# A change to a kernel

A Trainium2 kernel in Tile. Each change is traced through the code before it is run; then its result is given, and at the end why.

## The inputs

From the reference program:

~~~python
D_MODEL = 1024
BATCH = 1
SEQ = 512
DEPTH = 1
D_MIX = D_MODEL
ATT_HEADS = 8
ATT_KV_HEADS = 2
ATT_HEAD_DIM = 64
WINDOW = 128
ATT_BLOCK = 128
GLA_HEADS = 4
GLA_DK = 64
GLA_DV = 128
GLA_GATE_RANK = 16
GLA_TAU = 16.0
GLA_CHUNK = 64
PEER_HEADS = 8
PEER_QDIM = 256
N_KEYS = 128
N_EXPERTS = N_KEYS * N_KEYS
PEER_TOPK = 16
PEER_BLOCK = 128
NORM_EPS = 1e-6
ATT_Q_W = ATT_HEADS * ATT_HEAD_DIM
ATT_KV_W = ATT_KV_HEADS * ATT_HEAD_DIM
GLA_QK_W = GLA_HEADS * GLA_DK
GLA_V_W = GLA_HEADS * GLA_DV
IN_SIZES = (ATT_Q_W, ATT_KV_W, ATT_KV_W, GLA_QK_W, GLA_QK_W, GLA_V_W, GLA_V_W, GLA_GATE_RANK)
IN_WIDTH = sum(IN_SIZES)
kernel_name = "hymba_swa_sink_gla_peer_adaln"
_drawn_inputs = setup_inputs
def setup_inputs(seed: int = 0) -> dict:
    key = jax.random.key(seed)
    ks = jax.random.split(key, 20)
    f32 = jnp.float32
    nrm = lambda k, shape, s: jax.random.normal(k, shape, f32) * s
    L = DEPTH
    return {
        "x": nrm(ks[0], (BATCH, SEQ, D_MODEL), 1.0),
        "c": nrm(ks[1], (BATCH, D_MODEL), 1.0),
        "w_ada": nrm(ks[2], (L, D_MODEL, 6 * D_MODEL), 0.5 * D_MODEL ** -0.5),
        "b_ada": nrm(ks[3], (L, 6 * D_MODEL), 0.02),
        "norm1_w": 1.0 + nrm(ks[4], (L, D_MODEL), 0.02),
        "w_in": nrm(ks[5], (L, D_MODEL, IN_WIDTH), D_MODEL ** -0.5),
        "attn_sinks": nrm(ks[6], (L, ATT_HEADS), 0.5),
        "gla_gate_up": nrm(ks[7], (L, GLA_GATE_RANK, GLA_QK_W), GLA_GATE_RANK ** -0.5),
        "gla_gate_bias": nrm(ks[8], (L, GLA_QK_W), 0.1),
        "gla_norm_w": 1.0 + nrm(ks[9], (L, GLA_DV), 0.02),
        "w_out": nrm(ks[10], (L, D_MIX, D_MODEL), D_MIX ** -0.5),
        "norm2_w": 1.0 + nrm(ks[11], (L, D_MODEL), 0.02),
        "peer_wq": nrm(ks[12], (L, D_MODEL, PEER_HEADS * PEER_QDIM), D_MODEL ** -0.5),
        "peer_subkeys": nrm(ks[13], (L, PEER_HEADS, 2, N_KEYS, PEER_QDIM // 2), (PEER_QDIM // 2) ** -0.5),
        "peer_u": nrm(ks[14], (L, N_EXPERTS, D_MODEL), D_MODEL ** -0.5),
        "peer_v": nrm(ks[15], (L, N_EXPERTS, D_MODEL), (PEER_HEADS * PEER_TOPK) ** -0.5),
        "final_norm_w": 1.0 + nrm(ks[16], (D_MODEL,), 0.02),
    }
def setup_inputs(seed=0):
    import zlib
    import numpy as np
    out = dict(_drawn_inputs(seed))
    spreads = {}
    factors = {'b_ada': 3.9,
     'norm1_w': 8.0,
     'attn_sinks': 180.879,
     'gla_gate_bias': 8.0,
     'gla_norm_w': 8.0,
     'norm2_w': 8.0,
     'peer_wq': 3.964,
     'peer_subkeys': 3.954,
     'peer_u': 4.394,
     'peer_v': 3.926,
     'final_norm_w': 24.939}
    for name, (base, spread) in spreads.items():
        noise = np.random.default_rng([zlib.crc32(name.encode()), seed]).standard_normal(out[name].shape)
        drawn = base * np.exp(spread * noise) if base else spread * noise
        out[name] = __import__('jax').numpy.asarray(drawn.astype(out[name].dtype))
    for name, factor in factors.items():
        out[name] = (out[name] * factor).astype(out[name].dtype)
    return out
~~~

## The kernel

This version passes the check below. Parts that the changes do not touch are left out, as marked.

~~~python
from contextlib import ExitStack, nullcontext
import concourse.bass as bass
import concourse.tile as tile
from concourse import mybir
from concourse._compat import with_exitstack
F32 = mybir.dt.float32
FR = mybir.dt.float32r
BF = mybir.dt.bfloat16
I32 = mybir.dt.int32
U32 = mybir.dt.uint32
AF = mybir.ActivationFunctionType
OP = mybir.AluOpType
AX = mybir.AxisListType
PSUM = bass.MemoryType.PSUM
P = 128
D = 1024
KD = 8
NT = 4
T = 512
# ... lines 20 to 23 left out
NL = 7
DENSE = (0, 1, 2)
# ... lines 26 to 40 left out
def peer_block_kernel(ctx: ExitStack, tc: tile.TileContext, a: dict, out: bass.AP):
    nc = tc.nc
    cp = ctx.enter_context(tc.tile_pool(name="cp", bufs=1, side="left"))
# ... lines 44 to 48 left out
    def raw(shape, name):
        return st.tile(shape, F32, tag="raw", bufs=3, name=name)
    def hilo(src, shape, name, lo_eng):
        pool, bufs = ring["hl"]
        hi = pool.tile(shape, FR, tag="hi", bufs=bufs, name=name + "h")
        lo = pool.tile(shape, FR, tag="lo", bufs=bufs, name=name + "l")
        nc.scalar.activation(hi, src, AF.Copy)
        lo_eng.tensor_tensor(lo, src, hi, OP.subtract)
        return hi, lo
    def mm3(acc, lh, ll, rh, rl, start, stop):
        nc.tensor.matmul(acc, lh, rh, start=start, stop=False)
        nc.tensor.matmul(acc, lh, rl, start=False, stop=False)
        return nc.tensor.matmul(acc, ll, rh, start=False, stop=stop)
    def bcast_load(t, src, n):
        return nc.sync.dma_start(t, bass.AP(tensor=src.tensor, offset=src.offset, ap=[[0, P], [1, n]]))
    def rstd_of(pool, ss, n, w, name, eng=None):
# ... lines 65 to 68 left out
        eng.tensor_scalar(m, ss, 1.0 / n, EPS, op0=OP.mult, op1=OP.add)
# ... lines 70 to 73 left out
        eng.tensor_scalar(t, t, -0.5, 1.5, op0=OP.mult, op1=OP.add)
# ... lines 75 to 81 left out
    iop = cp.tile([P, P], I32, name="iop")
    nc.gpsimd.iota(iop, pattern=[[1, P]], base=0, channel_multiplier=-1)
    ident = cp.tile([P, P], F32, name="ident")
    nc.vector.tensor_scalar(ident, iop, 0.0, None, op0=OP.is_equal)
    ion = cp.tile([P, P], F32, name="ion")
    nc.gpsimd.iota(ion, pattern=[[1, P]], base=0, channel_multiplier=0, allow_small_or_imprecise_dtypes=True)
    iob = cp.tile([P, 16], BF, name="iob")
    nc.vector.tensor_copy(iob, ion[:, :16])
    ones = cp.tile([P, P], F32, name="ones")
    nc.vector.memset(ones, 1.0)
# ... lines 92 to 95 left out
    scs = cp.tile([P, KD], F32, name="scs")
    x1d = dr.tile([NT, P, D], F32, name="x1d")
# ... lines 98 to 101 left out
    def bank(name, tag="m"):
        return banks["pool"].tile([P, 512], F32, tag=tag, bufs=BUFS[tag], name=name)
# ... lines 104 to 108 left out
    frG = frG_s.enter_context(tc.tile_pool(name="frG", bufs=1, side="right"))
    frT = frT_s.enter_context(tc.tile_pool(name="frT", bufs=1, side="right"))
    frA = frA_s.enter_context(tc.tile_pool(name="frA", bufs=1, side="right"))
    ring["hl"] = (frA, 3)
    qT = frT.tile([P, 4, T], F32, name="qT")
    kT = frT.tile([P, T], F32, name="kT")
    vN = frT.tile([P, NT, P], F32, name="vN")
    gate1b = frG.tile([P, D], F32, name="gate1b")
    la, gq, gk = [], [], []
    for i in range(2):
        for nm, lst in (("la", la), ("gq", gq), ("gk", gk)):
            lst.append(frG.tile([P, 2, 2, P], F32, tag="blk", bufs=6, name=f"{nm}{i}"))
    gv = [frG.tile([P, 512], F32, tag="gv", bufs=NT, name=f"gv{n}") for n in range(NT)]
    Eg = frG.tile([P, NL + 2, 512], F32, tag="Eg", bufs=1, name="Eg")
    gg = [Eg[:, n, :] for n in range(NT)]
    mixA = [frG.tile([P, 4, P], F32, tag="mixA", bufs=NT + 1, name=f"mixA{n}") for n in range(NT)]
    xn = list(zip(gv, gg))
    for n in range(NT):
        for q in range(2):
            nc.sync.dma_start(xn[n][q], a["x"][n * P:(n + 1) * P, q * 512:(q + 1) * 512])
    glrT = frA.tile([16, T], F32, name="glrT")
    gup = frA.tile([16, 256], F32, name="gup")
    am = frT.tile([P, 256], BF, name="am")
    nc.vector.memset(am, 0.0)
    identb = frT.tile([P, P], BF, name="identb")
    nc.vector.tensor_copy(identb, ident)
    nc.gpsimd.affine_select(am[:, :P], am[:, :P], pattern=[[1, P]], compare_op=OP.is_gt, fill=NEG,
# ... lines 136 to 159 stand in the diff
    S = [frG.tile([P, 2, P], F32, name=f"S{j}") for j in range(2)]
# ... lines 161 to 167 stand in the diff
        nc.scalar.activation(scs, cT, AF.Exp, scale=-1.0)
# ... lines 169 to 185 stand in the diff
            for q in range(2):
                qs = slice(q * 512, (q + 1) * 512)
                pb = pbank(f"gb{v}{q}")
                nc.tensor.matmul(pb, ones, acc[:, qs], start=True, stop=True)
                nc.vector.tensor_tensor(dst[:, qs], ba[:, qs], pb, OP.add)
        else:
            pb = bank(f"mt{v}") if pb is None else pb
            for i in range(KD):
                nc.tensor.matmul(pb[:, i:i + 1], acc[:, i * P:(i + 1) * P], ones[:, 0:1], start=True, stop=True)
            nc.vector.tensor_tensor(modT[:, v * 8:v * 8 + 8], pb[:, 0:8], badaT[:, v * 8:v * 8 + 8], OP.add)
            if v == 4:
                nc.vector.scalar_tensor_tensor(aT[:, 1, :], modT[:, v * 8:v * 8 + 8], 1.0, n2T, op0=OP.add, op1=OP.mult)
    hTh = frA.tile([P, KD, T], FR, name="hTh")
    hTl = frA.tile([P, KD, T], FR, name="hTl")
    wg = frA.tile([P, KD, 16], F32, name="wg")
    wgh = frA.tile([P, KD, 16], FR, name="wgh")
    wgl = frA.tile([P, KD, 16], FR, name="wgl")
    mtb = bank("mt")
    wraw = {}
    def fetch(src, g, w, name):
        wraw[name, g] = raw([P, KD, w], f"{name}{g}")
        nc.sync.dma_start(wraw[name, g], src)
    homes = ([qT[:, k, :] for k in range(4)] + [t.rearrange("p a b -> p (a b)") for t in mixA],
             [t.rearrange("p n j t -> p (n j t)") for i in range(2) for t in (la[i], gq[i], gk[i])]
             + [kT, vN.rearrange("p n t -> p (n t)")])
    def quarter_load(q):
        ws = homes[q % 2]
        if q % 2 == 0:
            for k in (0, 2):
                nc.sync.dma_start(qT[:, k:k + 2, :], a["w_mod"][q, :, k:k + 2, :])
        for k in range(0 if q % 2 else 4, KD):
            nc.sync.dma_start(ws[k], a["w_mod"][q, :, k, :])
    sums = {}
    def quarter_sum(q, ks):
        if q not in sums:
            sums[q] = frA.tile([P, D], F32, tag="m4", bufs=2, name=f"macc{q}")[:, :512]
        acc, ws = sums[q], homes[q % 2]
        for k in ks:
            if k == 0:
                nc.vector.tensor_scalar(acc, ws[k], scs[:, k:k + 1], None, op0=OP.mult)
            else:
                nc.vector.scalar_tensor_tensor(acc, ws[k], scs[:, k:k + 1], acc, op0=OP.mult, op1=OP.add)
    def quarter_columns(q):
        acc = sums.pop(q)
        for v in (1, 0):
            for i in range(2):
                o, e = v * 8 + 2 * q + i, v * 256 + i * P
                nc.tensor.matmul(mtb[:, o:o + 1], acc[:, e:e + P], ones[:, 0:1], start=True, stop=True)
    def quarter_rows(q):
        two = lambda t: t[:, 0:16].rearrange("p (v e) -> p v e", v=2)[:, :, 2 * q:2 * q + 2]
        nc.vector.tensor_tensor(two(modT), two(mtb), two(badaT), OP.add)
        nc.vector.scalar_tensor_tensor(aT[:, 0, 2 * q:2 * q + 2], modT[:, 8 + 2 * q:10 + 2 * q], 1.0,
                                       n1T[:, 2 * q:2 * q + 2], op0=OP.add, op1=OP.mult)
    dg = Eg[:, 6, :].rearrange("p (n t) -> p n t", n=NT)
    xts, h32s, rs, sss = {}, {}, [], []
    def square(n, q):
        if n % 2 == 0 and q == 0:
            sss.append(frA.tile([P, 2, 2], F32, tag="ss", bufs=2, name=f"ssa{n}"))
        nc.scalar.activation(Eg[:, 4 + q, :], xn[n][q], AF.Square, accum_out=sss[-1][:, n % 2, q:q + 1])
    def roots(eng):
        s = sss[-1]
        eng.tensor_tensor(s[:, :, 0], s[:, :, 0], s[:, :, 1], OP.add)
        rs.append(rstd_of(frA, s[:, :, 0], float(D), 2, f"ra{len(rs)}", eng))
    def xt_part(q, ns):
        if q not in xts:
            xts[q] = bank2(f"xt{q}")
        for i in range(2):
            e = (2 * q + i) % 4 * P
            for n in ns:
                nc.tensor.matmul(xts[q][:, i, n * P:(n + 1) * P], xn[n][q // 2][:, e:e + P], dg[:, n, :],
                                 start=True, stop=True)
    def h_row(k):
        src = xts[k // 2][:, k % 2, :]
        h32s[k] = frA.tile([P, T], F32, tag="h32", bufs=4, name=f"h32_{k}")
        for d in (hTh[:, k, :], h32s[k]):
            nc.scalar.activation(d, src, AF.Identity, bias=modT[:, k:k + 1], scale=aT[:, 0, k:k + 1])
        if k % 2:
            xts.pop(k // 2)
    def h_low(k):
        nc.vector.tensor_tensor(hTl[:, k, :], h32s.pop(k), hTh[:, k, :], OP.subtract)
# ... lines 266 to 276 stand in the diff
        ks = slice(4 * s, 4 * s + 4)
        nc.sync.dma_start(wraw["wi", g][:, ks, :], a["w_in"][g][:, ks, :])
    def first_products(k, accs):
        ops = []
        for g, s, p in accs:
            if g is None:
                ops.append((p, wgh[:, k, :], wgl[:, k, :]))
            else:
                h, l = w34[g, k // 4]
                ops.append((p, h[:, k % 4, s * P:(s + 1) * P], l[:, k % 4, s * P:(s + 1) * P]))
        jobs = [(p, h, hTh, k == 0, False) for p, h, l in ops]
        jobs[1:1] = [(ops[0][0], ops[0][2], hTh, False, False)]
        jobs += [(p, h, hTl, False, i == 0 and k == KD - 1) for i, (p, h, l) in enumerate(ops)]
        jobs += [(p, l, hTh, False, k == KD - 1) for p, h, l in ops[1:]]
        return [(lambda p=p, w=w, r=r, s=s, e=e: nc.tensor.matmul(p, w, r[:, k, :], start=s, stop=e))
                for p, w, r, s, e in jobs]
    def run(jobs):
        for j in jobs:
            j()
    with tc.manual_schedule(engines={mybir.EngineType.PE, mybir.EngineType.Activation, mybir.EngineType.DVE,
                                     mybir.EngineType.SP, mybir.EngineType.Pool}):
        quarter_load(0)
# ... lines 299 to 305 stand in the diff
            square(n, q)
        roots(nc.vector)
        for n in range(2):
            nc.vector.tensor_scalar(dg[:, n, :], ident, rs[0][:, n:n + 1], None, op0=OP.mult)
        for n, q in ((2, 0), (2, 1), (3, 0), (3, 1)):
            square(n, q)
        xt_part(0, (0, 1))
        roots(nc.gpsimd)
        for n in range(2, NT):
            nc.scalar.activation(dg[:, n, :], ident, AF.Copy, scale=rs[1][:, n - 2:n - 1])
# ... lines 316 to 328 stand in the diff
        A, B3, B4 = (None, 0, pg), [(3, s, p3[s]) for s in range(2)], [(4, s, p4[s]) for s in range(2)]
        quarter_columns(0)
        for q in range(4):
            k0, k1 = 2 * q, 2 * q + 1
# ... lines 333 to 391 stand in the diff
            fetch(src, g, w, name)
        r = wraw.pop((name, g))
        parts = []
        for s in range(2):
            parts.append(hilo(r[:, 4 * s:4 * s + 4, :], [P, 4, w], f"{name}{g}_{s}", engs[s]))
        return lambda k: (parts[k // 4][0][:, k % 4, :], parts[k // 4][1][:, k % 4, :])
    def evict(pt, dest, scale):
        if isinstance(dest, list):
            for i, d in enumerate(dest):
                nc.scalar.activation(d, pt[:, i * 256:(i + 1) * 256].rearrange("p (n t) -> p n t", n=2), AF.Copy,
                                     scale=scale)
        else:
            nc.scalar.activation(dest, pt, AF.Copy, scale=scale)
    def proj_T(g, dests, new_bank=pbank, scale=1.0):
        w = load_group(a["w_in"][g], g, 256, "wi", (nc.vector, nc.vector))
        for s in range(2):
# ... lines 408 to 413 left out
    def proj_N(g, dst, col):
        w = load_group(a["w_in"][g], g, 256, "wi", (nc.vector, nc.vector))
        for n in range(0, NT, 2):
            pt = pbank(f"pn{g}{n}").rearrange("p (a b) -> p a b", a=2)
            for s in range(2):
# ... lines 419 to 422 left out
                nc.scalar.activation(dst[n + s][:, col:col + 256], pt[:, s, :], AF.Copy)
    def decays():
        nc.scalar.activation(glrT, pg, AF.Copy)
        for j in range(2):
            pz = bank(f"pz{j}")
            nc.tensor.matmul(pz, gup[:, j * P:(j + 1) * P], glrT, start=True, stop=True)
            z = frA.tile([P, T], F32, tag="h32", bufs=4, name=f"z{j}")
            e = frA.tile([P, T], F32, tag="h32", bufs=4, name=f"e{j}")
# ... lines 431 to 434 left out
            for i in range(2):
                tsl = slice(i * 256, (i + 1) * 256)
                two = lambda t: t[:, tsl].rearrange("p (n t) -> p n t", n=2)
                nc.vector.scalar_tensor_tensor(la[i][:, :, j, :], two(z), 0.0, two(e), op0=OP.min, op1=OP.subtract)
    def attention(n):
        W = P if n == 0 else 256
        nh = W // P
        k0 = max(n - 1, 0) * P
        mask = am[:, 256 - W:]
        po = bank(f"po{n}", "po")
        for jj in range(2):
            sS = frT.tile([P, 4, W], F32, tag="sS", bufs=2, name=f"sS{n}{jj}")
            hs = slice(4 * jj, 4 * jj + 4)
            pa = [bank(f"sc{n}{jj}{s}").rearrange("p (j w) -> p j w", j=2) for s in range(2)]
            for s in range(2):
                nc.tensor.matmul(pa[s][:, :, :W], identb, mask[:, None, :].to_broadcast([P, 2, W]),
                                 start=True, stop=False)
            for j in range(2):
                for s in range(2):
                    r = slice(s * 64, s * 64 + 64)
                    nc.tensor.matmul(pa[s][:, j, :W], qT[r, 2 * jj + j, n * P:(n + 1) * P], kT[r, k0:k0 + W],
                                     start=False, stop=(j == 1))
            mx = frT.tile([P, 4], F32, tag="mx", bufs=2, name=f"mx{n}{jj}")
            nmx = frT.tile([P, 4], F32, tag="nmx", bufs=2, name=f"nmx{n}{jj}")
            Z = frT.tile([P, 4], F32, tag="Z", bufs=2, name=f"Z{n}{jj}")
            es = frT.tile([P, 4], F32, tag="es", bufs=2, name=f"es{n}{jj}")
            for s in range(2):
                nc.vector.tensor_reduce(mx[:, 2 * s:2 * s + 2], pa[s][:, :, :W], axis=AX.X, op=OP.max)
            nc.vector.tensor_tensor(mx, mx, sink[:, hs], OP.max)
            nc.vector.tensor_scalar(nmx, mx, -1.0, None, op0=OP.mult)
            for h in range(4):
                nc.scalar.activation(sS[:, h, :], pa[h // 2][:, h % 2, :W], AF.Exp, bias=nmx[:, h:h + 1], accum_out=Z[:, h:h + 1])
            nc.vector.tensor_tensor(es, sink[:, hs], mx, OP.subtract)
            nc.scalar.activation(es, es, AF.Exp)
            nc.vector.tensor_tensor(Z, Z, es, OP.add)
            nc.vector.reciprocal(Z, Z)
            for h in range(4):
                nc.vector.tensor_scalar(sS[:, h, :], sS[:, h, :], Z[:, h:h + 1], None, op0=OP.mult)
            per = 4 // nh
            for hp in range(0, 4, per):
                heads = (0, 2, 1, 3)[hp:hp + per]
                PT = frT.tile([P, per, nh, P], F32, tag="PT", bufs=2, name=f"PT{n}{jj}{hp}")
                pt = bank(f"pt{n}{jj}{hp}", "pt").rearrange("p (a b c) -> p a b c", a=per, b=nh)
                for i, h in enumerate(heads):
                    for b in range(nh):
                        nc.tensor.transpose(pt[:, i, b, :], sS[:, h, b * P:(b + 1) * P], ident)
                nc.scalar.activation(PT, pt, AF.Copy)
                for i0 in range(0, per, 2):
                    for b in range(nh):
                        for i in (i0, i0 + 1):
                            s, j = divmod(heads[i], 2)
# ... lines 486 to 488 left out
        nc.scalar.activation(mixA[n].rearrange("p a b -> p (a b)"), po, AF.Copy)
    def gla_prep(i):
        flat = lambda t: t.rearrange("p n j t -> p (n j t)")
        q, k = flat(gq[i]), flat(gk[i])
        b = frG.tile([P, 512], F32, tag="b", bufs=1, name=f"b{i}")
        for n in range(2):
            c2 = slice(n * 256, (n + 1) * 256)
            nc.vector.tensor_tensor_scan(b[:, c2], sm, flat(la[i])[:, c2], 0.0, op0=OP.mult, op1=OP.add)
        E = Eg
        grp = lambda t, w: t.rearrange("p (g w) -> p g w", w=w)
        for L in range(NL):
            m = 64 >> L
            bv = grp(b, 2 * m)
            nc.vector.tensor_tensor(grp(E[:, L, :], 2 * m), bv, bv[:, :, m - 1:m].to_broadcast([P, 256 // m, 2 * m]),
                                    OP.subtract)
        bv = grp(b, P)
        nc.vector.tensor_tensor(grp(E[:, NL, :], P), bv, bv[:, :, P - 1:P].to_broadcast([P, 4, P]), OP.subtract)
        nc.scalar.activation(E[:, :NL, :], E[:, :NL, :], AF.Abs)
        nc.scalar.activation(E[:, :NL + 1, :], E[:, :NL + 1, :], AF.Exp, scale=-1.0 / TAU)
        nc.scalar.activation(E[:, NL + 1, :], b, AF.Exp, scale=1.0 / TAU)
        for L in range(NL):
            m = 64 >> L
            ev = grp(E[:, L, :], 2 * m)
            nc.vector.tensor_tensor(ev[:, :, m:], ev[:, :, m:], grp(q, 2 * m)[:, :, m:], OP.mult)
            nc.vector.tensor_tensor(ev[:, :, :m], ev[:, :, :m], grp(k, 2 * m)[:, :, :m], OP.mult)
        kl = frG.tile([P, 512], F32, tag="kl", bufs=2, name=f"kl{i}")
        qe = frG.tile([P, 512], F32, tag="qe", bufs=2, name=f"qe{i}")
        el = frG.tile([P, 4], F32, tag="el", bufs=2, name=f"el{i}")
# ... lines 517 to 566 stand in the diff
            gsl = slice(h * P, (h + 1) * P)
            if n > 0:
                nc.tensor.matmul(go[:, gsl], qe[:, off + j * P:off + (j + 1) * P], S[j][:, s, :], start=True, stop=False)
            nc.tensor.matmul(go[:, gsl], at[:, 2 * s + j], gv[n][:, gsl], start=(n == 0), stop=True)
        if n < NT - 1:
            pk = bank(f"pk{n}", "pt")
            for j in range(2):
                nc.tensor.transpose(pk[:, j * P:(j + 1) * P], kl[:, off + j * P:off + (j + 1) * P], ident)
            kn = frG.tile([P, 256], F32, tag="kn", bufs=1, name=f"kn{n}")
            nc.scalar.activation(kn, pk[:, :256], AF.Copy)
            pS = bank(f"pS{n}", "pt")
            for h in range(4):
                j, s = divmod(h, 2)
                nc.tensor.matmul(pS[s * 64:s * 64 + 64, j * P:(j + 1) * P], kn[:, h * 64:(h + 1) * 64],
                                 gv[n][:, h * P:(h + 1) * P], start=True, stop=True)
            for h in range(4):
                j, s = divmod(h, 2)
                r = slice(s * 64, s * 64 + 64)
                nc.vector.scalar_tensor_tensor(S[j][r, s, :], S[j][r, s, :], el[r, n % 2 * 2 + j:n % 2 * 2 + j + 1],
                                               pS[r, j * P:(j + 1) * P], op0=OP.mult, op1=OP.add)
        sq = frG.tile([P, P], F32, tag="gsq", bufs=1, name=f"gsq{n}")
        ss = frG.tile([P, 4], F32, tag="gss", bufs=2, name=f"gss{n}")
        for h in range(4):
            nc.scalar.activation(sq, go[:, h * P:(h + 1) * P], AF.Square, accum_out=ss[:, h:h + 1])
        r4 = rstd_of(frG, ss, float(P), 4, f"gr{n}")
        for h in range(4):
            gsl = slice(h * P, (h + 1) * P)
# ... lines 594 to 600 left out
    def gla_gate(n):
# ... lines 602 to 605 left out
            nc.tensor.transpose(pt[:, h * P:(h + 1) * P], gv[n][:, h * P:(h + 1) * P], ident)
        gh = frG.tile([P, 512], FR, tag="gv", bufs=NT, name=f"gh{n}")
        gl = frG.tile([P, 512], FR, tag=("kl", "qe")[n % 2], bufs=2, name=f"gl{n}")
        nc.scalar.activation(gh, pt, AF.Copy)
        nc.vector.tensor_tensor(gl, pt, gh, OP.subtract)
        al = frG.tile([P, 4, P], FR, tag="mixA", bufs=NT + 1, name=f"al{n}")
        ah = frG.tile([P, 4, P], FR, tag="blk", bufs=6, name=f"ah{n}")
        nc.scalar.activation(ah, mixA[n], AF.Copy)
        nc.vector.tensor_tensor(al, mixA[n], ah, OP.subtract)
        mixd[n] = ([ah[:, k, :] for k in range(4)] + [gh[:, k * P:(k + 1) * P] for k in range(4)],
                   [al[:, k, :] for k in range(4)] + [gl[:, k * P:(k + 1) * P] for k in range(4)])
    mixd, ungated = {}, []
    for s in range(2):
        evict(p3[s], [t[:, :, s, :] for t in gq], 0.125)
    del p3
    decays()
# ... lines 622 to 627 stand in the diff
    vT = frA.tile([P, T], F32, tag="h32", bufs=4, name="vT")
    proj_T(2, (kT, vT))
    pv = bank("pv")
    for n in range(NT):
        nc.tensor.transpose(pv[:, n * P:(n + 1) * P], vT[:, n * P:(n + 1) * P], ident)
    nc.scalar.activation(vN.rearrange("p a b -> p (a b)"), pv, AF.Copy)
    gla_scores(0)
    attention(0)
# ... lines 636 to 654 stand in the diff
    for t in gg:
        g3 = t.rearrange("p (a b) -> p a b", b=P)
        nc.vector.tensor_tensor(g3, g3, gnw[:, None, :].to_broadcast([P, 4, P]), OP.mult)
    gla_state(2, True)
    gla_state(3, True)
    frA_s.close()
    frT_s.close()
    frW_s = ExitStack()
    frW = frW_s.enter_context(tc.tile_pool(name="frW", bufs=1, side="right", reuse_waits="tile"))
    h2p = ctx.enter_context(tc.tile_pool(name="h2p", bufs=1, side="left", reuse_waits="tile"))
    h2Th = h2p.tile([P, KD, T], FR, name="h2Th")
    h2Tl = h2p.tile([P, KD, T], FR, name="h2Tl")
    h2n = h2p.tile([P, D], F32, name="h2n")
    ix_u = h2p.tile([P, P], I32, name="ix_u")
    ix_v = h2p.tile([P, P], I32, name="ix_v")
    gg_g = h2p.tile([P, P], F32, name="gg_g")
    hl = ctx.enter_context(tc.tile_pool(name="hl", bufs=1, side="left", reuse_waits="tile"))
    ring["hl"] = (hl, 4)
    def mixers(n0):
        pair = (n0, n0 + 1)
        x1s = []
        for n in pair:
            x1s.append(frW.tile([P, D], F32, tag="x1", bufs=4, name=f"x1_{n}"))
            nc.sync.dma_start(x1s[-1], a["x"][n * P:(n + 1) * P, :])
        for q in range(2):
            qs = slice(q * 512, (q + 1) * 512)
            pw = [bank(f"pw{n}{q}") for n in pair]
            for k4 in range(0, KD, 4):
                wo = raw([P, 4, 512], f"wo{n0}{q}{k4}")
                nc.sync.dma_start(wo, a["w_out"][:, k4:k4 + 4, qs])
                for j in range(0, 4, 2):
                    oh, ol = hilo(wo[:, j:j + 2, :], [P, 2, 512], f"wo{n0}{q}{k4}{j}", nc.vector)
                    for k in (k4 + j, k4 + j + 1):
                        for i, n in enumerate(pair):
                            mm3(pw[i], mixd[n][0][k], mixd[n][1][k], oh[:, k % 2, :], ol[:, k % 2, :], k == 0,
                                k == KD - 1)
            for i, n in enumerate(pair):
                mg = frW.tile([P, 512], F32, tag="mg", bufs=2, name=f"mg{n}{q}")
                nc.vector.tensor_tensor(mg, pw[i], gate1b[:, qs], OP.mult)
                nc.vector.tensor_tensor(x1s[i][:, qs], x1s[i][:, qs], mg, OP.add)
        for i, n in enumerate(pair):
            second_norm(n, x1s[i])
    def second_norm(n, x1):
        xn2 = frW.tile([P, D], F32, tag="xn2", bufs=2, name=f"xn2_{n}")
# ... lines 699 to 701 left out
        r = rstd_of(frW, ss, float(D), 1, f"rb{n}")
        nc.vector.tensor_scalar(xn2, x1, r, None, op0=OP.mult)
        if n == 0:
            h32 = frW.tile([P, KD, P], F32, name="h2_0")
        else:
            if n == 1:
                second_norm.h32 = frG.tile([P, NL + 2, 512], F32, tag="Eg", bufs=1, name="h2_123")
            h32 = second_norm.h32[:, 2 * n - 2:2 * n, :].rearrange("p a (b c) -> p (a b) c", c=P)
        for half in range(2):
            if half == 0 and n % 2 == 0:
                second_norm.two = bank2(f"x2t{n}")
            pt = second_norm.two[:, half] if n % 2 == 0 else bank(f"x2t{n}{half}", ("pt", "po")[half])
# ... lines 714 to 717 left out
            for i in range(4):
                k = 4 * half + i
                if i % 2:
                    nc.vector.tensor_scalar(h32[:, k, :], pt[:, i, :], aT[:, 1, k:k + 1], modT[:, 24 + k:25 + k],
                                            op0=OP.mult, op1=OP.add)
                else:
                    nc.scalar.activation(h32[:, k, :], pt[:, i, :], AF.Identity, bias=modT[:, 24 + k:25 + k],
                                         scale=aT[:, 1, k:k + 1])
        nc.scalar.activation(h2Th[:, :, n * P:(n + 1) * P], h32, AF.Copy)
        nc.vector.tensor_tensor(h2Tl[:, :, n * P:(n + 1) * P], h32, h2Th[:, :, n * P:(n + 1) * P], OP.subtract)
        if n == GB:
            two = bank2("h2n")
            for half in range(2):
                pb = two[:, half]
                for i in range(4):
                    nc.tensor.transpose(pb[:, i * P:(i + 1) * P], h32[:, 4 * half + i, :], ident)
                nc.scalar.activation(h2n[:, half * 512:(half + 1) * 512], pb, AF.Copy)
    gsp = dr.tile([P // 4, 2, P, 2, TU], F32, name="gsp")
    ges, last_gelu = {}, {}
    def u_load(c):
        u_part.raw[c % 2] = raw([P, 2, KD, P], f"u{c}")
        nc.sync.dma_start(u_part.raw[c % 2], a["uT"][c // 4 + (c % 2) * (P // 4)])
# ... lines 740 to 752 left out
    def u_part(c, lo_eng=None, after=None):
# ... lines 754 to 756 left out
        with tc.issue_after(gelus[-4].ins) if len(gelus) > 3 and lo_eng is None else nullcontext():
            uh, ul = hilo(u_part.raw[c % 2][:, j], [P, KD, P], f"uc{c}", lo_eng or nc.vector)
        with tc.issue_after(after.ins) if after is not None else nullcontext():
# ... lines 760 to 764 left out
    u_part.raw = {}
# ... lines 766 to 770 left out
    def candidates(n, h0, nh):
# ... lines 772 to 774 left out
        nc.gpsimd.tensor_tensor(cas[:, :, 0:16], v2, v1[:, :, 0:1].to_broadcast([P, nh, 16]), OP.add)
        nc.gpsimd.tensor_tensor(cas[:, :, 16:72].rearrange("p h (r c) -> p h r c", c=8),
                                v1[:, :, 1:8, None].to_broadcast([P, nh, 7, 8]),
                                v2[:, :, None, 0:8].to_broadcast([P, nh, 7, 8]), OP.add)
        nc.gpsimd.tensor_tensor(cas[:, :, 72:80], v1[:, :, 8:16], v2[:, :, 0:1].to_broadcast([P, nh, 8]), OP.add)
        bv, bp = BV[n], BP[n]
        for i in range(nh):
            h = h0 + i
            ca = cas[:, i, :]
            cb = CB[h % 2]
            nc.vector.max(bv[:, h, 0:8], ca)
            nc.vector.max_index(bp[:, h, 0:8], bv[:, h, 0:8], ca)
            nc.vector.match_replace(cb, bv[:, h, 0:8], ca, FMIN)
            nc.vector.max(bv[:, h, 8:16], cb)
            nc.vector.max_index(bp[:, h, 8:16], bv[:, h, 8:16], cb)
    def wq_head(h):
# ... lines 791 to 794 left out
        pq = [pbank(f"pq{h}{s}") if h == 0 else bank(f"pq{h}{s}", "m" if h % 2 == 0 else ("pt", "po")[s]) for s in range(2)]
        width = T // 2 if h < 2 else T
        for t0 in range(0, T, width):
            ts = slice(t0, t0 + width)
            for s in range(2):
# ... lines 800 to 803 left out
                nc.scalar.activation(qh[:, s, ts], pq[s][:, ts], AF.Copy)
        two = bank2(f"pss{h}")
        for n0 in range(0, NT, 2):
            pt = two[:, n0 // 2].rearrange("p (a b c) -> p a b c", a=2, b=2)
# ... lines 808 to 812 left out
            nc.scalar.activation(sc, pt, AF.Copy)
# ... lines 814 to 829 left out
    heads = {}
    def route_heads():
        g = rt.tile([P, NT, 16, 8], F32, name="g")
        kb = rt.tile([P, 2, NT, 16, 8], BF, name="kb")
        zz = rt.tile([P, NT, 8], F32, name="zz")
        tmp = rt.tile([P, 4, NT, 16, 8], F32, tag="gs", bufs=2, name="rtmp")
        pf, rf, k2 = tmp[:, 0], tmp[:, 1], tmp[:, 2]
        pr, k1 = tmp[:, 3].bitcast(U32), tmp[:, 3]
        bv = BVa[:, 0].rearrange("p n h k -> p n k h")
        bp = BVa[:, 1].bitcast(U32).rearrange("p n h k -> p n k h")
        nc.vector.tensor_tensor(g, bv, bv[:, :, 0:1].to_broadcast([P, NT, 16, 8]), OP.subtract)
# ... lines 841 to 846 left out
        nc.vector.tensor_scalar(k1, rf, -1.0, 0.0, op0=OP.add, op1=OP.max)
# ... lines 848 to 860 left out
        heads["ti"] = tib = rt.tile([P, NT, 2, 16, 8], BF, name="tib")
# ... lines 862 to 867 left out
        I = rt.tile([P, 2, P], F32, tag="I", bufs=3, name=f"I{n}")
# ... lines 869 to 900 left out
    CG = 8
# ... lines 902 to 905 left out
    def gate_transposes(n):
# ... lines 907 to 915 left out
        pair = lambda v: v.rearrange("p (g r) -> p g r", r=2)
# ... lines 917 to 920 left out
    def gate_parts(n):
        gp3, pt, r = trs[n][1:]
        pair = lambda v: v.rearrange("p (g r) -> p g r", r=2)
# ... lines 924 to 927 left out
    def gate_rest(n):
        gp3, pt, r = trs[n][1:]
        pair = lambda v: v.rearrange("p (g r) -> p g r", r=2)
# ... lines 931 to 1089 left out
    def weigh():
        while waiting:
            sl = waiting.pop(0)
# ... lines 1093 to 1124 left out
    rt = rt_s.enter_context(tc.tile_pool(name="rt", bufs=1, side="right", reuse_waits="tile"))
# ... lines 1126 to 1140 left out
    CB = [msc[:, 768 + i * 80:768 + (i + 1) * 80] for i in range(2)]
# ... lines 1142 to 1235 left out
    pacc = ctx.enter_context(tc.tile_pool(name="pacc", bufs=1, space=PSUM, side="right", reuse_waits="tile"))
    acc = [pacc.tile([P, 512], F32, name=f"acc{i}") for i in range(2 * len(DENSE))]
# ... lines 1238 to 1303 left out
    def loads(i):
        at = lambda x, n: step[x] <= i + n
# ... lines 1306 to 1326 left out
    hl, bufs = ring["hl"]
# ... lines 1328 to 1331 left out
    def prep(i, extra=()):
# ... lines 1333 to 1338 left out
        else:
            src = vraw.pop(c)
            h, l = halves([P, D], f"vc{c}")
            A = gates_r[c // CG][:, :, c % CG, :]
# ... lines 1343 to 1399 left out
        nc.scalar.activation(half(w, q), half(w, q), AF.Copy, scale=fin[n][4])
# ... lines 1401 to 1412 left out
    def gate2_sums():
        assert all(f is gather_v for f, s in gathers[gather_to.n:])
        for q in range(2):
            pb = pbank(f"g2b{q}")
# ... lines 1417 to 1470 left out
    w2 = spare("w2")
# ... lines 1472 to 1492 left out
    nc.vector.tensor_scalar(half(w2, 1), half(w2, 1), fin[n2][4], None, op0=OP.mult)
    store(n2, 1, w2)
def layouts(inp):
# ... lines 1496 to 1501 left out
    wa = g["w_ada"][0]
# ... lines 1503 to 1512 left out
    heads = np.arange(512).reshape(8, 64)
# ... lines 1514 to 1547 left out
~~~

## The check

Each version is built for the chip and then run in the instruction-level simulator with its race detector on. The run must end, and the outputs must be finite and agree with the reference within bounds. A version can fail by a data race, a semaphore race, a deadlock, NaN or inf, wrong values, a read of memory that it has not written, or a refusal by the build. The simulator fills memory that was never written with NaN and refuses most reads of bytes that still belong to an earlier tile. Tile gives a tile its slot at its first write; tiles of one tag take their slots in the order in which the code first writes them, while other ready work may be reordered; a deadlock over slots is found when the kernel is built.

## Change 1, to the kernel above

~~~diff
--- before.py
+++ after.py
@@ -136,24 +136,24 @@
                             base=0, channel_multiplier=-1)
     nc.gpsimd.affine_select(am[:, P:], am[:, P:], pattern=[[-1, P]], compare_op=OP.is_ge, fill=NEG,
                             base=0, channel_multiplier=1)
-    LW = range(2, NL)
-    lm = frG.tile([P, NL + 1, 32], BF, name="lm")
-    ia = frA.tile([P, 32], I32, tag="h32", bufs=4, name="ia")
-    ib = frA.tile([P, 32], I32, tag="h32", bufs=4, name="ib")
-    nc.gpsimd.iota(ia, pattern=[[1, 32]], base=0, channel_multiplier=0)
-    for b in range(4):
-        nc.gpsimd.iota(ib[b * 32:(b + 1) * 32], pattern=[[0, 32]], base=0, channel_multiplier=1)
-    xf = frA.tile([P, 2, 32], F32, name="xf")
+    LW = range(1, NL)
+    lm = frG.tile([P, NL, 64], BF, name="lm")
+    ia = frA.tile([P, 64], I32, tag="h32", bufs=4, name="ia")
+    ib = frA.tile([P, 64], I32, tag="h32", bufs=4, name="ib")
+    nc.gpsimd.iota(ia, pattern=[[1, 64]], base=0, channel_multiplier=0)
+    for b in range(2):
+        nc.gpsimd.iota(ib[b * 64:(b + 1) * 64], pattern=[[0, 64]], base=0, channel_multiplier=1)
+    xf = frA.tile([P, 2, 64], F32, name="xf")
     nc.vector.tensor_tensor(xf[:, 1], ia, ib, OP.subtract)
     nc.vector.tensor_tensor(ia, ia, ib, OP.bitwise_xor)
     nc.vector.tensor_copy(xf[:, 0], ia)
-    nc.vector.tensor_scalar(lm[:, NL, :], xf[:, 1], 0.0, None, op0=OP.is_gt)
-    nc.vector.tensor_tensor(xf[:, 0], xf[:, 0], lm[:, NL, :], OP.mult)
+    nc.vector.tensor_scalar(lm[:, NL - 1, :], xf[:, 1], 0.0, None, op0=OP.is_gt)
+    nc.vector.tensor_tensor(xf[:, 0], xf[:, 0], lm[:, NL - 1, :], OP.mult)
     for L in LW:
         m = 64 >> L
-        nc.vector.tensor_scalar(lm[:, L, :], xf[:, 0], float(m), None, op0=OP.is_ge)
-        nc.vector.scalar_tensor_tensor(lm[:, L, :], xf[:, 0], float(2 * m), lm[:, L, :], op0=OP.is_lt, op1=OP.mult)
-    nc.vector.tensor_scalar(lm[:, NL, :], xf[:, 1], 0.0, None, op0=OP.is_equal)
+        nc.vector.tensor_scalar(lm[:, L - 1, :], xf[:, 0], float(m), None, op0=OP.is_ge)
+        nc.vector.scalar_tensor_tensor(lm[:, L - 1, :], xf[:, 0], float(2 * m), lm[:, L - 1, :], op0=OP.is_lt, op1=OP.mult)
+    nc.vector.tensor_scalar(lm[:, NL - 1, :], xf[:, 1], 0.0, None, op0=OP.is_equal)
     sm = frG.tile([P, 256], F32, name="sm")
     nc.vector.memset(sm, 1.0)
     nc.vector.memset(sm.rearrange("p (a b) -> p a b", a=2)[:, :, 0:1], 0.0)
@@ -161,7 +161,7 @@
     for t in S:
         nc.gpsimd.memset(t, 0.0)
     atz = [frG.tile([P, 4, P], F32, name=f"at{i}") for i in range(NT)]
-    atc = [frG.tile([P, 4, 32], F32, name=f"atc{i}") for i in range(2)]
+    atc = [frG.tile([P, 4, 64], F32, name=f"atc{i}") for i in range(2)]
     for t in atz + atc:
         nc.gpsimd.memset(t, 0.0)
     def silu_c():
@@ -169,17 +169,22 @@
         nc.vector.tensor_scalar(scs, scs, 1.0, None, op0=OP.add)
         nc.vector.reciprocal(scs, scs)
         nc.vector.tensor_tensor(scs, scs, cT, OP.mult)
-    def mod_part(v, pool, tag, bufs, pb=None, dst=None):
+    def mod_part(v, pool, tag, bufs, pb=None, dst=None, ws=None):
         acc = pool.tile([P, D], F32, tag=tag, bufs=bufs, name=f"macc{v}")
-        for k2 in range(0, KD, 2):
-            w = raw([P, 2, D], f"wa{v}_{k2}")
-            nc.sync.dma_start(w, a["w_ada"][k2 * P:(k2 + 2) * P, (v - 2) * D:(v - 1) * D].rearrange("(k p) d -> p k d", p=P))
-            for i in range(2):
-                k = k2 + i
-                if k == 0:
-                    nc.vector.tensor_scalar(acc, w[:, i, :], scs[:, 0:1], None, op0=OP.mult)
-                else:
-                    nc.vector.scalar_tensor_tensor(acc, w[:, i, :], scs[:, k:k + 1], acc, op0=OP.mult, op1=OP.add)
+        cs = slice((v - 2) * D, (v - 1) * D)
+        for k in range(KD):
+            if ws is not None:
+                w = ws[k]
+                nc.sync.dma_start(w, a["w_ada"][k * P:(k + 1) * P, cs])
+            else:
+                if k % 2 == 0:
+                    w2 = raw([P, 2, D], f"wa{v}_{k}")
+                    nc.sync.dma_start(w2, a["w_ada"][k * P:(k + 2) * P, cs].rearrange("(k p) d -> p k d", p=P))
+                w = w2[:, k % 2, :]
+            if k == 0:
+                nc.vector.tensor_scalar(acc, w, scs[:, 0:1], None, op0=OP.mult)
+            else:
+                nc.vector.scalar_tensor_tensor(acc, w, scs[:, k:k + 1], acc, op0=OP.mult, op1=OP.add)
         if dst is not None:
             ba = pool.tile([P, D], F32, tag=tag, bufs=bufs, name=f"ba{v}")
             bcast_load(ba, a["b_ada"][0:1, v * D:(v + 1) * D], D)
@@ -266,11 +271,11 @@
     w34 = {}
     def w_alloc(g, s):
         w34[g, s] = [frA.tile([P, 4, 256], FR, tag=t, bufs=3, name=f"wi{g}_{s}{t}") for t in ("hi", "lo")]
-    def w_split(g, s):
+    def w_high(g, s):
+        nc.scalar.activation(w34[g, s][0], wraw["wi", g][:, 4 * s:4 * s + 4, :], AF.Copy)
+    def w_low(g, s):
         h, l = w34[g, s]
-        w = wraw["wi", g][:, 4 * s:4 * s + 4, :]
-        nc.scalar.activation(h, w, AF.Copy)
-        nc.gpsimd.tensor_tensor(l, w, h, OP.subtract)
+        nc.vector.tensor_tensor(l, wraw["wi", g][:, 4 * s:4 * s + 4, :], h, OP.subtract)
     def w_load(g, s):
         if s == 0:
             wraw["wi", g] = raw([P, KD, 256], f"wi{g}")
@@ -299,7 +304,6 @@
         nc.sync.dma_start(wg, a["w_glr"])
         w_load(3, 0)
         quarter_load(1)
-        w_load(3, 1)
         w_load(4, 0)
         silu_c()
         for n, q in ((0, 0), (0, 1), (1, 0), (1, 1)):
@@ -316,13 +320,13 @@
         quarter_sum(0, range(KD))
         xt_part(0, (2, 3))
         quarter_load(2)
+        w_load(3, 1)
         w_load(4, 1)
         nc.scalar.activation(wgh, wg, AF.Copy)
-        nc.gpsimd.tensor_tensor(wgl, wg, wgh, OP.subtract)
         w_alloc(3, 0)
-        w_split(3, 0)
         w_alloc(4, 0)
         w_alloc(3, 1)
+        w_high(3, 0)
         pg = pbank("pglr")[:16, :]
         p3 = [pbank("pj30"), bank("pj31")]
         p4 = [bank("pj40", "pt"), bank("pj41", "po")]
@@ -333,59 +337,58 @@
             nxt = q + 1
             if nxt < 4:
                 quarter_sum(nxt, (0,))
+            if q == 0:
+                nc.vector.tensor_tensor(wgl, wg, wgh, OP.subtract)
+                w_low(3, 0)
             quarter_rows(q)
-            if q == 1:
-                h_row(k0)
-                w_split(4, 0)
-                h_row(k1)
-            else:
-                h_row(k0)
-                h_row(k1)
+            h_row(k0)
+            h_row(k1)
             if q == 0:
-                w_split(3, 1)
-            j0, j1 = (first_products(k, [A] + B3 + (B4 if q > 1 else [])) for k in (k0, k1))
+                w_high(4, 0)
+            elif q == 1:
+                w_high(3, 1)
             if nxt < 4:
                 quarter_sum(nxt, (1, 2))
             h_low(k0)
             if nxt < 4:
                 quarter_sum(nxt, (3, 4))
             h_low(k1)
+            if q < 2:
+                w_low(*((4, 0), (3, 1))[q])
             if nxt < 4:
                 quarter_sum(nxt, (5, 6, 7))
-            run(j0)
             if q == 0:
+                run(first_products(k0, [A] + B3))
                 xt_part(1, range(NT))
-                run(j1[:3])
+                run(first_products(k1, [A] + B3))
+                run(first_products(k0, B4))
                 quarter_columns(1)
-                run(j1[3:])
+                run(first_products(k1, B4))
                 quarter_load(3)
                 bcast_load(sink, a["sinks"], 8)
                 bcast_load(gnw, a["gnw"], P)
                 nc.sync.dma_start(gup, a["gup"])
                 fetch(a["w_in"][0], 0, 256, "wi")
-            elif q == 1:
-                run(j1)
+                continue
+            run(first_products(k0, [A] + B3 + B4))
+            if nxt < 4:
+                xt_part(nxt, range(NT))
+            jobs = first_products(k1, [A] + B3 + B4)
+            run(jobs[:6])
+            if nxt < 4:
+                quarter_columns(nxt)
+            run(jobs[6:])
+            jobs = None
+            if q == 1:
                 w34.pop((3, 0))
+                w34.pop((4, 0))
                 w_alloc(4, 1)
-                w_split(4, 1)
-                xt_part(2, range(NT))
-                for k in range(4):
-                    ops = B4
-                    run(first_products(k, ops))
-                    if k == 0:
-                        quarter_columns(2)
-                w34.pop((4, 0))
-            elif q == 2:
-                xt_part(3, range(NT))
-                run(j1[:6])
-                quarter_columns(3)
-                run(j1[6:])
-            else:
-                run(j1)
+                w_high(4, 1)
+                w_low(4, 1)
     w34.clear()
     wraw.pop(("wi", 3))
     wraw.pop(("wi", 4))
-    j0 = j1 = A = B3 = B4 = ops = None
+    jobs = A = B3 = B4 = None
     del mtb
     def load_group(src, g, w, name, engs):
         if (name, g) not in wraw:
@@ -517,50 +520,51 @@
         nc.vector.tensor_tensor(kl, E[:, NL, :], k, OP.mult)
         nc.vector.tensor_tensor(qe, E[:, NL + 1, :], q, OP.mult)
         nc.vector.tensor_copy(el, grp(E[:, NL + 1, :], P)[:, :, P - 1])
-        preps[i] = q, k, E, kl, qe, el
+        qk = E[:, NL + 1, :]
+        nc.gpsimd.tensor_tensor(qk, q, k, OP.mult)
+        pb = bank(f"pd{i}")
+        for n in range(2):
+            for j in range(2):
+                for s in range(2):
+                    o = 4 * n + 2 * s + j
+                    nc.tensor.matmul(pb[:, o:o + 1], qk[s * 64:s * 64 + 64, n * 256 + j * P:n * 256 + (j + 1) * P],
+                                     ones[s * 64:s * 64 + 64, 0:1], start=True, stop=True)
+        pd = frG.tile([P, 2, 4], F32, tag="pd", bufs=2, name=f"pd{i}")
+        nc.vector.tensor_copy(pd.rearrange("p n h -> p (n h)"), pb[:, 0:8])
+        preps[i] = E, pd, kl, qe, el
     preps = {}
     def gla_scores(n):
-        q, k, E = preps[n // 2][:3]
+        E, pd = preps[n // 2][:2]
         off = n % 2 * 256
         U16 = mybir.dt.uint16
         late = lambda v, m: v.rearrange("p (g w) -> p g w", w=2 * m)[:, :, m:]
-        at, tc32 = atz[n], atc[n % 2]
+        at, tc64 = atz[n], atc[n % 2]
         pa = bank2(f"pa{n}").rearrange("p s (j w) -> p (s j) w", j=2)
         heads = [(j, s, slice(s * 64, s * 64 + 64), off + j * P) for j in range(2) for s in range(2)]
         for j, s, r, c in heads:
             nc.tensor.matmul(pa[:64, 2 * s + j, :64], E[r, 0, c:c + 64], E[r, 0, c + 64:c + P], start=True, stop=True)
-        for B in (0, 64):
-            for j, s, r, c in heads:
-                nc.tensor.matmul(pa[B:B + 32, 2 * s + j, 64:96], E[r, 1, c + B:c + B + 32],
-                                 E[r, 1, c + B + 32:c + B + 64], start=True, stop=True)
         nc.scalar.activation(at[:64, :, 64:], pa[:64, :, :64], AF.Copy)
-        for B in (0, 64):
-            nc.scalar.activation(at[B:B + 32, :, B + 32:B + 64], pa[B:B + 32, :, 64:96], AF.Copy)
-        for L in (*LW, NL):
-            m = 64 >> L
-            for b0 in (0, 64):
+        for L in LW:
+            lo = 64 + (L - 1) * 32
+            for B in (0, 64):
                 for j, s, r, c in heads:
-                    for b in (b0, b0 + 32):
-                        cb = slice(c + b, c + b + 32)
-                        if L < NL:
-                            lo = 96 + (L - 2) * 16
-                            nc.tensor.matmul(pa[b:b + 32, 2 * s + j, lo:lo + 16], E[r, L, cb], late(E[r, L, cb], m),
-                                             start=True, stop=True)
-                        else:
-                            nc.tensor.matmul(pa[b:b + 32, 2 * s + j, 176:208], k[r, cb], q[r, cb], start=True, stop=True)
+                    cb = slice(c + B, c + B + 64)
+                    nc.tensor.matmul(pa[B:B + 64, 2 * s + j, lo:lo + 32], E[r, L, cb], late(E[r, L, cb], 64 >> L),
+                                     start=True, stop=True)
         for L in LW:
             m = 64 >> L
-            lo = 96 + (L - 2) * 16
-            nc.vector.copy_predicated(tc32.rearrange("p h (g w) -> p h g w", w=2 * m)[:, :, :, m:],
-                                      late(lm[:, L, :], m).bitcast(U16)[:, None].to_broadcast([P, 4, 16 // m, m]),
-                                      pa[:, :, lo:lo + 16].rearrange("p h (g w) -> p h g w", w=m))
-        nc.vector.copy_predicated(tc32, lm[:, NL, :].bitcast(U16)[:, None].to_broadcast([P, 4, 32]), pa[:, :, 176:208])
-        for b in range(0, P, 32):
-            nc.scalar.activation(at[b:b + 32, :, b:b + 32], tc32[b:b + 32], AF.Copy)
+            lo = 64 + (L - 1) * 32
+            nc.vector.copy_predicated(tc64.rearrange("p h (g w) -> p h g w", w=2 * m)[:, :, :, m:],
+                                      late(lm[:, L - 1, :], m).bitcast(U16)[:, None].to_broadcast([P, 4, 32 // m, m]),
+                                      pa[:, :, lo:lo + 32].rearrange("p h (g w) -> p h g w", w=m))
+        nc.vector.copy_predicated(tc64, lm[:, NL - 1, :].bitcast(U16)[:, None].to_broadcast([P, 4, 64]),
+                                  pd[:, n % 2, :][:, :, None].to_broadcast([P, 4, 64]))
+        for b in (0, 64):
+            nc.scalar.activation(at[b:b + 64, :, b:b + 64], tc64[b:b + 64], AF.Copy)
     def gla_state(n, gated):
         at = atz[n]
         off = n % 2 * 256
-        kl, qe, el = preps[n // 2][3:]
+        kl, qe, el = preps[n // 2][2:]
         go = bank(f"go{n}", "po")
         for h in range(4):
             j, s = divmod(h, 2)
@@ -622,6 +626,11 @@
     for s in range(2):
         evict(p4[s], [t[:, :, s, :] for t in gk], 1.0)
     del p4
+    pair = lambda t: t.rearrange("p a b -> p (a b)")
+    two = [frT.tile([P, 4, 256], F32, tag="sS", bufs=2, name=f"wm{i}") for i in range(2)]
+    mod_part(2, frA, "m4", 2, dst=gate1b, ws=[pair(t) for t in two] + [pair(Eg[:, 4:6, :]), pair(Eg[:, 7:9, :])] +
+             [pair(t[:, i:i + 2, :]) for t in (qT, Eg) for i in (0, 2)])
+    two = None
     proj_T(0, (qT[:, 0, :], qT[:, 1, :]), scale=0.125)
     gla_prep(0)
     proj_T(1, (qT[:, 2, :], qT[:, 3, :]), bank, scale=0.125)
@@ -636,19 +645,18 @@
     gla_scores(1)
     gla_prep(1)
     proj_N(5, gv, 0)
-    mod_part(2, frA, "m4", 2, dst=gate1b)
     attention(1)
     proj_N(6, gv, 256)
-    mod_part(3, frA, "m4", 2)
     gla_scores(2)
     gla_state(0, False)
     attention(2)
     gla_scores(3)
     gla_state(1, False)
     proj_N(7, gg, 0)
-    mod_part(4, frA, "m4", 2)
     attention(3)
     proj_N(8, gg, 256)
+    mod_part(3, frA, "m4", 2)
+    mod_part(4, frA, "m4", 2)
     for t in gg:
         nc.scalar.activation(t, t, AF.Silu)
     tc.keep_in_program_order(nc.scalar.preload_act_table_set("natural_log_exp_and_others"))
~~~

### Trace

1. Hunks in order.
- Masks: `LW` becomes 1..6, `lm` is [P,7,64] bf16 indexed `L-1`, `ia`, `ib`, `xf` widen to 64 columns.
- `atc` widens to [P,4,64].
- `mod_part` takes optional staging views `ws`.
- `w_split` becomes `w_high` (ACT) and `w_low` (DVE, was GpSimd); tags "hi"/"lo", bufs 3.
- `w_load(3, 1)` moves after `quarter_load(2)`; the `wgl` subtract moves to DVE inside the loop.
- The q loop is reordered; B4 products run from q=0.
- `gla_prep` gains `qk` (GpSimd), a PSUM bank `pd{i}`, eight matmuls, and an SBUF tile `pd`.
- `gla_scores` uses 64-wide blocks; the diagonal comes from `pd`.
- `preps` slice becomes `[2:]`.
- `mod_part(2)` moves early, staged in two "sS" tiles, `Eg` and `qT`; `mod_part(3)` and `mod_part(4)` move later.

2. Masks. `ia` is the column 0..63, `ib` is the partition mod 64. `xf[:,0]` is xor times (col>row). For L=1, m=32, the slot is 0 and the test is 32 ≤ xor < 64. For L=6, m=1, the slot is 5. Slot `NL-1`=6 is scratch and then the diagonal. All seven slots are written with no overlap.

3. Score columns. `lo = 64 + (L-1)*32` gives 64 at L=1, 128 at L=3, 224 at L=6, ending at 256. `pa` is rearranged to 4 heads of w columns; with two 512-column banks and j=2, w=256, so it fits exactly. `late(E[r,L,cb], m)` picks 32 of 64 columns, matching the output width of 32. The predicate shape [P,4,32//m,m] is [P,4,1,32] at L=1 and [P,4,32,1] at L=6, matching `tc64`. Index `2*s+j` puts s=0 (rows 0–63) in the first bank and s=1 (rows 64–127) in the second, so each row tile owns its bank here. Entries of `tc64` below the diagonal keep the memset zero, as `lm` is zero there.

4. hi/lo slots, three per tag. First writes of hi: (3,0) before the loop, (4,0) at q=0, (3,1) at q=1, (4,1) at the end of q=1. The fourth needs the slot of (3,0) or (4,0). Their last readers are the products for k=3, run at q=1 before `w34.pop` and `w_alloc(4, 1)`. No cycle forms. The writes of lo follow the same order.

5. Reads of splits. q=0: `w_low(3,0)` follows `w_high(3,0)`; `w_high(4,0)` then `w_low(4,0)` precede the B4 products for k=0,1. q=1 (k=2,3) uses (3,0) and (4,0). q=2 (k=4,5) uses (3,1), split at q=1, and (4,1), split at the end of q=1. `wgl` is written at q=0 after `wgh`. `w_load(3,1)` is traced before `w_high(3,1)`. Every operand has a writer.

6. Accumulation flags. With `[A]+B3`, k=0 starts `pg` and `p3`. With `B4` alone, k=0 starts both `p4` banks in the first job list, and each op gets h·hTh, h·hTl and l·hTh once. At k=7 every group gets one stop. `xt_part(nxt)` follows `h_row` of the earlier pair, and `quarter_columns(nxt)` follows `quarter_sum(nxt,(5,6,7))`. The sums match the earlier version.

7. Early `mod_part(2)`. `ws` has 2+2+4 = 8 views, each [P,1024]: wm0, wm1, `Eg[4:6]`, `Eg[7:9]`, `qT[0:2]`, `qT[2:4]`, `Eg[0:2]`, `Eg[2:4]`. Is live data overwritten? `Eg[0:4]` holds half of x, last read by `xt_part(3)`. `Eg[4:6]` is Square scratch. `dg` is `Eg[6]` and is skipped. `qT` held quarter 2 weights, consumed at q=1, and `proj_T(0, ...)` writes it later. `mixers` reloads x from DRAM. The two "sS" tiles are released after their reads, before `attention(0)` takes the tag; they are 4 KiB each, equal to `sS` at W=256. The "m4" sums are popped before `acc` and `ba` take the two slots. This place holds.

8. Late `mod_part(3)` and `mod_part(4)` write `modT[:,24:40]` and `aT[:,1]`, first read in `second_norm`, and run before `frA_s.close()`. Closed by that order.

9. `qk = E[:, NL+1, :]`. It is written after `qe` and `el` read that slice, on the same tile, so the write waits for both reads. All GpSimd operands are in SBUF. `pd[:, n%2, 2*s+j]` is the per-partition sum over 64 dims of q·k, matching the head index of `at`. Columns 0..7 of `pb` are all written before the copy. The values are right.

10. The eight `pd` matmuls. The loop is `for j: for s:` with `o = 4*n + 2*s + j`:
- trip 1: n=0, j=0, s=0, operands on partitions 0–63, output `pb[:, 0:1]`;
- trip 2: s=1, operands `qk[64:128]` and `ones[64:128]`, output `pb[:, 2:3]`;
- trip 5: n=1, s=0, output column 4; trip 8: s=1, column 7.
The contraction is 64 rows, so s=0 sits on row tile 0 and s=1 on row tile 64. Each output covers all 128 partitions of one bank, `pb = bank(f"pd{i}")`, one tile of [P,512].

11. Is anything ordering trips 1 and 2? They write disjoint columns and share no read-after-write; only PE queue order lies between them. The Trainium skill, "TensorE: Matmul & The Clock Gate", states that matmuls in distinct row groups run concurrently, starting about 4 ns apart. The Trainium skill, "PSUM — Partial Sum Buffer", states that different row tiles may not access one bank at the same time, that software must synchronise them, and that a different address in the same bank and quadrant still collides; at one or two columns the measured result is silently wrong sums. Tile gives two PE instructions queue order only, which does not cover row tiles. Seven alternations per call therefore write one bank and all four quadrants from two row tiles without a wait.

12. Comparison with the other row-tiled sites. `attention` takes `pa[s]`, one bank per s, and `gla_scores` splits s across `bank2`. The `pS` matmuls share a bank but contract over all 128 rows and differ by column tile. The `pd` loop is the only printed site that mixes row tiles of one tiling mode in one bank. The body of `bank2` and the ring sizes `BUFS` are left out.

13. Space. `atc` grows by 1 KiB, `lm` by 384 bytes, `xf` by 256 bytes, `pd` by 64 bytes; the total cannot be formed from the printed lines.

14. Weighing. Steps 2–9 close on values, writers and slots. The fault of step 11 is present on every schedule and is first met in `gla_prep(0)`, between `pb[:, 0:1]` and `pb[:, 2:3]`. A refusal for space remains possible but unproven. The forecast is a PSUM bank conflict, reported as a data race.

Verdict before the run: it fails with a data race (chance of passing: 24 in 100).

### Result

The version failed with a data race.

~~~text
PsumBankConflict: PSUM bank conflict (core 0): PE WRITE(pd0_693) and the earlier PE WRITE(pd0_693) both use PSUM bank 2, partitions 0-31, and nothing orders them: the earlier instruction is PE instruction #225 and engine PE is only synchronized with PE instructions through #220. PSUM collision: two Tensor Engine matmuls from different row tiles (stationary operands at SBUF partitions 0 and 64, tiling mode 64x128) write the same PSUM bank quadrant (partitions 0-127 and 0-127) without ordering. The PE array runs different row tiles of one tiling mode concurrently; on trn2 this is NRT error 1004 (PSUM_COLLISION) at 4 or more fp32 columns per matmul and silently wrong sums at 1-2 columns.
Prior Instruction I-694 :  PE Matmult wait:S[Pool_49]>=22 out=[dt.float32@pd0_693_set:[[512, 128], [1, 1]]] in=[dt.float32@ones_79_set:[[128, 64], [1, 1]], dt.float32@Eg_113_set+4096:[[4608, 64], [1, 128]]] start_tensor_calc=True stop_tensor_calc=True tile_size=(64, 128) tile_position=(0, 0) 
Current Instruction I-695 :  PE Matmult out=[dt.float32@pd0_693_set+2:[[512, 128], [1, 1]]] in=[dt.float32@ones_79_set+8192:[[128, 64], [1, 1]], dt.float32@Eg_113_set+299008:[[4608, 64], [1, 128]]] start_tensor_calc=True stop_tensor_calc=True tile_size=(64, 128) tile_position=(64, 0) 
~~~

## Trying a fix

Step 11 of the trace found it: instructions #220 and #225 write `pd0_693` in bank 2 at `tile_position=(0, 0)` and `(64, 0)`, columns 0 and 2, from `Eg_113_set` and `ones_79_set`. The slip occurs only there. One full 128-row contraction against a two-column selector of row halves removes the row tiles.

~~~diff
--- before.py
+++ after.py
@@ -155,4 +155,8 @@
         nc.vector.scalar_tensor_tensor(lm[:, L - 1, :], xf[:, 0], float(2 * m), lm[:, L - 1, :], op0=OP.is_lt, op1=OP.mult)
     nc.vector.tensor_scalar(lm[:, NL - 1, :], xf[:, 1], 0.0, None, op0=OP.is_equal)
+    xsel = xf[:, 0, 0:2]
+    nc.vector.memset(xsel, 0.0)
+    for s in range(2):
+        nc.vector.memset(xsel[s * 64:s * 64 + 64, s:s + 1], 1.0)
     sm = frG.tile([P, 256], F32, name="sm")
     nc.vector.memset(sm, 1.0)
@@ -526,10 +530,10 @@
         for n in range(2):
             for j in range(2):
-                for s in range(2):
-                    o = 4 * n + 2 * s + j
-                    nc.tensor.matmul(pb[:, o:o + 1], qk[s * 64:s * 64 + 64, n * 256 + j * P:n * 256 + (j + 1) * P],
-                                     ones[s * 64:s * 64 + 64, 0:1], start=True, stop=True)
+                o = 4 * n + 2 * j
+                nc.tensor.matmul(pb[:, o:o + 2], qk[:, n * 256 + j * P:n * 256 + (j + 1) * P], xsel,
+                                 start=True, stop=True)
         pd = frG.tile([P, 2, 4], F32, tag="pd", bufs=2, name=f"pd{i}")
-        nc.vector.tensor_copy(pd.rearrange("p n h -> p (n h)"), pb[:, 0:8])
+        nc.vector.tensor_copy(pd.rearrange("p n (s j) -> p n s j", s=2),
+                              pb[:, 0:8].rearrange("p (n j s) -> p n s j", n=2, j=2))
         preps[i] = E, pd, kl, qe, el
     preps = {}
~~~

Four matmuls now contract over all 128 rows, so one row tile writes the bank. Column `s` of `xsel` keeps rows 64s to 64s+63, and the copy restores index 2s+j. No slot or space is added: `xf[:, 0]` is spent after the masks and `frA` closes after `gla_prep(1)`. The new view of the copy could be refused. The early stop also left `gla_scores` with 64-wide blocks and the moved `mod_part(3)` and `mod_part(4)` calls untested, which is the main risk. Chance of passing: 84 in 100.

The patched version passed the check.

The run confirms that the build accepts the new view and that the pair in `pd0_693` is gone. The patched version was not run on a chip. The patch cures the fault: one full-height row tile replaces two, and no wait is added; it gives up only the spread over row tiles. One reading in the try is false: "instructions #220 and #225 write `pd0_693`". #225 is the earlier write; #220 only marks how far PE was "synchronized with PE instructions".

## Why change 1 failed

The rule comes from the message and from the Trainium skill, "PSUM — Partial Sum Buffer": different row tiles of one tiling mode run concurrently and may not write one bank quadrant unsynchronised, even at disjoint columns. Before the change the diagonal came from `k[r, cb]` and `q[r, cb]` into `pa[b:b + 32, 2 * s + j, 176:208]`, which keeps each `s` in a bank of its own. A chip would be harmed: the page reports silently wrong sums at 1-2 columns.

The trace in hindsight. The forecast before the first run was right; steps 10 and 11 decided it. One detail of step 8 is false: `modT[:, 32:40]` is first read inside `mod_part(4)` itself, by the line that forms `aT[:, 1, :]`, and the printed lines of `second_norm` read only `modT[:, 24:32]` and `aT[:, 1]`; the conclusion of the step stands. Step 3 (w=256, one bank per s) and the matching claim in step 12 rested on the left-out body of `bank2`. The build did not refuse for space, which settles the doubt in steps 13 and 14. The patched version keeps the change's masks, splits, staging and 64-wide blocks and passed, so no second fault lay behind the first in the simulator.

To carry over. When matmuls slice their operands at different start partitions (here 0 and 64) and write one PSUM tile, check whether any two from different row tiles of one tiling mode share a bank quadrant with no wait or explicit drain between them; disjoint columns and PE queue order do not separate such row tiles.
